# A change to a kernel

A Trainium2 kernel in raw Bass. Each change is traced through the code before it is run; then its result is given, and at the end why.

## The inputs

From the reference program:

~~~python
D_MODEL = 1024
BATCH = 1
SEQ = 256
DEPTH = 1
N_BRANCH = 4
BRANCH_W = D_MODEL // 2
DN_HEADS = 4
DN_DK = BRANCH_W // DN_HEADS
DN_DV = BRANCH_W // DN_HEADS
DN_CHUNK = 64
CONV_W = 4
GM_GROUPS = 4
GM_CH = BRANCH_W // GM_GROUPS
GM_CHUNK = 128
SW_HEADS = 8
SW_KV_HEADS = 2
SW_HD = BRANCH_W // SW_HEADS
SW_WINDOW = 128
SW_BLOCK = 128
MEM_LEN = 256
XM_HEADS = 4
XM_HD = BRANCH_W // XM_HEADS
EPS = 1e-6
NEG_INF = -1e30
IN_SPLITS = [
    3 * BRANCH_W,
    BRANCH_W,
    DN_HEADS,
    DN_HEADS,
    2 * BRANCH_W,
    BRANCH_W,
    SW_HEADS * SW_HD,
    SW_KV_HEADS * SW_HD,
    SW_KV_HEADS * SW_HD,
    BRANCH_W,
    XM_HEADS * XM_HD,
    BRANCH_W,
    N_BRANCH * D_MODEL,
]
D_IN = sum(IN_SPLITS)
DEPTH_2 = 2
N_MIXERS = 2
RMS_EPS = 1e-6
FFN_HIDDEN = 2816
Q_BLOCK = 128
NEG = -1e30
MLA_HEADS = 16
MLA_Q_LORA = 384
MLA_KV_LORA = 256
MLA_NOPE = 64
MLA_ROPE = 32
MLA_V = 64
ROPE_THETA = 10000.0
NSA_HEADS = 16
NSA_GROUPS = 4
NSA_QK = 64
NSA_V = 64
def setup_inputs(seed=0):
    out = dict(first_inputs(seed))
    for name, value in second_inputs(seed + 1).items():
        if name != "x":
            out[name + "_2"] = value
    return out
def setup_inputs(seed=0):
    import zlib
    import numpy as np
    out = dict(_drawn_inputs(seed))
    spreads = {}
    factors = {'norm_mem': 5.956,
     'sinks': 6.086,
     'ffn_norm_a_2': 8.0,
     'mix_norm_2': 8.0,
     'ffn_norm_b_2': 8.0,
     'final_norm_2': 32.648,
     'mla_q_norm_2': 8.0,
     'mla_kv_norm_2': 8.0,
     'nsa_cmp_pos_k_2': 22.44,
     'nsa_cmp_pos_v_2': 30.912,
     'rel_bias_2': 4.884}
    for name, (base, spread) in spreads.items():
        noise = np.random.default_rng([zlib.crc32(name.encode()), seed]).standard_normal(out[name].shape)
        drawn = base * np.exp(spread * noise) if base else spread * noise
        out[name] = __import__('jax').numpy.asarray(drawn.astype(out[name].dtype))
    for name, factor in factors.items():
        out[name] = (out[name] * factor).astype(out[name].dtype)
    return out
~~~

## The kernel

This version passes the check below. Parts that the changes do not touch are left out, as marked.

~~~python
import numpy as np
from contextlib import ExitStack
import concourse.bass as bass
from concourse import mybir
F32 = mybir.dt.float32
F32R = mybir.dt.float32r
ALU = mybir.AluOpType
ACT = mybir.ActivationFunctionType
AX = mybir.AxisListType
P = 128
S = 256
TT = S // P
D = 1024
KC = D // P
TW = 2048
CW = TW // KC
SLOTS = 3
EPS = 1e-6
# ... lines 19 to 22 left out
NBR = 4
# ... lines 24 to 44 left out
        for half in range(2):
# ... lines 46 to 60 left out
PLAN = plan()
USED = {"ba": KC * P, "ng": KC * P, "uq0": 1536, "uq1": 1536, "uq2": 1536, "uq3": 1536}
TILE = {n: i for i, n in enumerate(PLAN)}
# ... lines 64 to 101 left out
    half = MLA_R // 2
# ... lines 103 to 174 left out
    last = np.concatenate([win_m[:, 512:640], np.zeros((D, 64), np.float32), rope, rope[:, 16:],
                           rope[:, :16]], axis=1)
# ... lines 177 to 217 left out
def build(nc, A, out):
    ctx = ExitStack()
    with ctx:
# ... lines 221 to 228 left out
        xs = sb("xs", [P, TT, D])
# ... lines 230 to 236 left out
        with nc.sbuf_tensor("scr_a", [P, 2048], F32), nc.sbuf_tensor("nt_y", [P, 2, KC, S], F32R) as nt_y, \
                nc.sbuf_tensor("scr_b", [P, 3072], F32), nc.sbuf_tensor("nt_m", [P, 2, KC, S], F32R) as nt_m:
# ... lines 239 to 246 left out
        ps = [ctx.enter_context(nc.psum_tensor(f"ps{i}", [P, 512], F32)) for i in range(4)]
# ... lines 248 to 260 left out
        ident, upto, before, ones = (c_(n, P) for n in ("ident", "upto", "before", "ones"))
        causal, window = c_("causal", 256), c_("window", 256)
        used_small = [0]
        def tiny(w):
            used_small[0] += w
            assert used_small[0] <= 1000
            return small[:, used_small[0] - w:used_small[0]]
        def r3(ap, a):
            return ap.rearrange("p (a b) -> p a b", a=a)
# ... lines 270 to 281 left out
        mg = carve(scr, [("sg", 2048), ("prod", 2048), ("m", 2048), ("o", 2048), ("post", 1024)])
# ... lines 283 to 296 left out
        def s_(name):
            if name not in sems:
                sems[name] = ctx.enter_context(nc.semaphore(name))
            return sems[name]
        raw_here = [s_(f"raw_here{i}") for i in range(SLOTS)]
        w_high, w_low, w_used = s_("w_high"), s_("w_low"), s_("w_used")
# ... lines 303 to 307 left out
        def split_high(act, t, i=None):
            act.wait_ge(raw_here[t % SLOTS], val(16 * (t // SLOTS + 1), by(i, 16)))
            if t >= SLOTS:
                act.wait_ge(w_used, val(t - SLOTS + 1, by(i, SLOTS)))
            n = TW if i is not None else USED.get(PLAN[t], TW)
            nc.scalar.activation(high[t % SLOTS][:, 0:n], raw[t % SLOTS][:, 0:n], ACT.Copy).then_inc(w_high, 1)
        def split_low(dve, t, i=None):
            dve.wait_ge(w_high, val(t + 1, by(i, SLOTS)))
            n = TW if i is not None else USED.get(PLAN[t], TW)
            nc.vector.tensor_tensor(low[t % SLOTS][:, 0:n], raw[t % SLOTS][:, 0:n],
                                    high[t % SLOTS][:, 0:n].bitcast(F32), ALU.subtract).then_inc(w_low, 1)
# ... lines 319 to 322 left out
        class Chain:
            def __init__(self, eng, name):
                self.eng, self.sem, self.n = eng, s_(name), 0
# ... lines 326 to 333 left out
        as3 = lambda ap, n: ap.rearrange("p (t c) -> p t c", t=n)
        NTM, NTY = (nt_m[:, 0], nt_m[:, 1]), (nt_y[:, 0], nt_y[:, 1])
        TURNS = {
# ... lines 337 to 353 left out
        def pe_turn(pe, name, waits={}):
# ... lines 355 to 363 left out
        def act_turn(act, name, banks=slice(None)):
            _, _, gain, high_, _ = TURNS[name]
# ... lines 366 to 376 left out
        def dve_turn(dve, name, banks=slice(None)):
            _, _, gain, high_, low_ = TURNS[name]
            for b, count, chunks in turn_banks(name)[banks]:
                dve.wait_ge(turn_high, count)
                if gain is None:
                    n = len(chunks)
                    last = nc.vector.tensor_tensor(low_[:, 2 * b:2 * b + n, :], r3(turn_bank(name, b)[:, 0:256 * n], n),
                                                   high_[:, 2 * b:2 * b + n, :].bitcast(F32), ALU.subtract)
                else:
                    for c in chunks:
                        at = 256 * (c - 2 * b)
                        last = nc.vector.scalar_tensor_tensor(
                            out=low_[:, c, :], in0=ps[b][:, at:at + 256], scalar=vcol(gain, c),
                            in1=high_[:, c, :].bitcast(F32), op0=ALU.mult, op1=ALU.subtract)
                last.then_inc(turn_low, 1)
        def turn_done(name):
            return turn_at[name] + len(turn_banks(name))
        x_ready = s_("x_ready")
        UPDATES = ["post", "ffn0", "mla", "ffn1", "ffn2", "nsa", "ffn3"]
        NORM_OF = {"f0": "post", "mx0": "ffn0", "f1": "mla", "f2": "ffn1", "mx1": "ffn2", "f3": "nsa",
                   "final": "ffn3"}
        PARTS = 4
        def updated(name, part=PARTS - 1):
# ... lines 400 to 405 stand in the diff
        SPREAD = ["f0", "f1", "f2", "mx1", "f3"]
        norm_src = {"mem": scr[:, 0:TT * D].rearrange("p (t c) -> p t c", t=TT)}
        norm_ss = {n: tiny(TT) for n in NORMS}
        norm_ms = {n: tiny(TT) for n in NORMS}
        norm_rs = {n: tiny(TT) for n in NORMS}
        half_rs = {n: tiny(TT) for n in LATE}
        power = tiny(16)
# ... lines 413 to 419 stand in the diff
            src = norm_src.get(name, x)
            for t in tiles:
                if name == "mem":
                    act.wait_ge(mem_here[t], 16)
# ... lines 424 to 430 stand in the diff
            n = NORMS.index(name)
            for t in tiles:
                pool.wait_ge(norm_sum, TT * n + t + 1)
                nc.gpsimd.tensor_scalar(norm_ms[name][:, t:t + 1], norm_ss[name][:, t:t + 1], 1.0 / D, EPS, ALU.mult,
                                        ALU.add).then_inc(norm_mean, 1)
                pool.wait_ge(norm_mean, TT * n + t + 1)
                nc.gpsimd.tensor_tensor(norm_rs[name][:, t:t + 1], norm_ms[name][:, t:t + 1], power[:, 0:1],
                                        ALU.pow).then_inc(norm_root, 1)
        def root_here(eng, name, t=TT - 1):
            eng.wait_ge(norm_root, TT * NORMS.index(name) + t + 1)
        def dve_norm(dve, name):
            src = norm_src.get(name, x)
            for t in range(TT):
                root_here(dve, name, t)
                nc.vector.tensor_scalar(xs[:, t, :], src[:, t, :], norm_rs[name][:, t:t + 1], None, ALU.mult)\
# ... lines 446 to 468 left out
        def pe_late_turn(pe, name, t, chunks, part):
            pe.wait_ge(x_ready, updated(NORM_OF[name], part))
            for c in chunks:
                ins = nc.tensor.transpose(late_bank(name, c)[:, P * t:P * t + P], x[:, t, P * c:P * c + P], ident)
                if t == TT - 1 and c % 2:
                    ins.then_inc(late_turned, 1)
        def pe_late_turn_both(pe, name, part):
            for t in range(TT):
                pe_late_turn(pe, name, t, (2 * part, 2 * part + 1), part)
# ... lines 478 to 484 left out
        def dve_late_turn(dve, name, chunks):
            for c in chunks:
                dve.wait_ge(late_high, pair_at(name, c))
                nc.vector.scalar_tensor_tensor(out=ntl[:, c, :], in0=late_bank(name, c), scalar=vcol(LATE_GAIN[name], c),
                                               in1=nth[:, c, :].bitcast(F32), op0=ALU.mult,
                                               op1=ALU.subtract).then_inc(late_low, 1)
# ... lines 491 to 507 left out
        def act_late_root(act, name):
            n = SPREAD.index(name)
            act.wait_ge(late_spread, n + 1)
            nc.scalar.activation(root_row[:, :], ps[0][:, 0:S], ACT.Copy).then_inc(late_root, 1)
        def root_row_here(eng, name):
            eng.wait_ge(late_root, SPREAD.index(name) + 1)
        root_two = root_row[:, :].unsqueeze(1).broadcast_to([P, 2, S])
        def split_product(out_, stat, mov, first, last):
            nc.tensor.matmul(out_, stat[0], mov[0], start=first, stop=False, skip_group_check=True)
            nc.tensor.matmul(out_, stat[0], mov[1], start=False, stop=False, skip_group_check=True)
            return nc.tensor.matmul(out_, stat[1], mov[0], start=False, stop=last, skip_group_check=True)
        def slot(t, k, w):
            return [h[t % SLOTS][:, 0:k * w].rearrange("p (k w) -> p k w", k=k) for h in (high, low)]
        def weights_here(pe, t, i=None):
            pe.wait_ge(w_low, val(t + 1, by(i, SLOTS)))
# ... lines 523 to 528 left out
        def by_feature(out_, wt, col, act_, ks, k0=0, pe=None, after=None):
# ... lines 530 to 542 left out
        def by_token(out_, wt, col, n, act_, ks, t, k0=0, pe=None, after=None):
# ... lines 544 to 548 left out
        NT_ = (nth, ntl)
        def pe_plain(pe, name, kind, after=None, acts=NT_):
            t, out_ = TILE[name], ps[bank_of(name)]
            weights_here(pe, t)
            if UNIT[name] >= 2:
                pe.wait_ge(bank_done[UNIT[name] % 2], plain_free(name))
            if kind == "F":
                for j in range(2):
                    last = by_feature(out_[:, S * j:S * j + S], slot(t, KC, CW), P * j, acts, KC, 0, pe,
                                      None if j else after)
            elif kind == "T":
                for j in range(TT):
                    last = by_token(out_[:, CW * j:CW * j + CW], slot(t, KC, CW), 0, CW, acts, KC, j, 0, pe,
                                    None if j else after)
            elif kind == "FT":
                by_feature(out_[:, 0:S], slot(t, KC, CW), 0, NT_, KC)
                for j in range(TT):
                    last = by_token(out_[:, S + P * j:S + P * j + P], slot(t, KC, CW), P, P, NT_, KC, j)
            elif kind == "TF":
                for j in range(TT):
                    by_token(out_[:, P * j:P * j + P], slot(t, KC, CW), 0, P, NT_, KC, j, 0, pe,
                             None if j else after)
                last = by_feature(out_[:, S:2 * S], slot(t, KC, CW), P, NT_, KC)
            else:
                last = by_feature(out_[:, 0:S], slot(t, KC, P), 0, NT_, KC)
            last.then_inc(w_used, 1)
        def pe_half(pe, name, kind, j):
            t, out_ = TILE[name], ps[bank_of(name)]
# ... lines 577 to 585 left out
        def pe_first_feature(pe, name, norm):
            t, out_ = TILE[name], ps[bank_of(name)]
# ... lines 588 to 611 left out
        def read_bank(eng, name):
            eng.wait_ge(w_used, TILE[name] + 1)
            return ps[bank_of(name)]
        def bank_read(name, ins):
            ins.then_inc(bank_done[UNIT[name] % 2], 1)
        def wait_bank(eng, name):
            eng.wait_ge(bank_done[UNIT[name] % 2], UNIT[name] // 2 + 1)
# ... lines 619 to 676 left out
        def pe_y_out(pe, y, first):
            name = Y_OUT[y]
            t, out_, acts = TILE[name], ps[bank_of(name)], TURNS[y][3:5]
# ... lines 680 to 683 left out
            def part(j, ks):
# ... lines 685 to 697 left out
        def pe_units(pe, first, n, lead, ready, fill=None, y=None):
# ... lines 699 to 786 left out
        def dve_units(dve, ch, first, n, evac, lead, sinks=False, y=None):
            for a in range(first, first + n + 4):
                if a == first + 2:
                    lead()
                if a < first + n:
# ... lines 792 to 809 left out
                    elif u["scale"] is None:
                        ins = nc.vector.tensor_tensor(at_nm[r], at_mx[r], q_negscale, ALU.mult)
# ... lines 812 to 829 left out
        def rep(ap, n):
            return ap.unsqueeze(1).broadcast_to([ap.shape[0], n, ap.shape[1]])
# ... lines 832 to 834 left out
        def zeroed_here(eng, name):
            eng.wait_ge(zeroed, ZEROED.index(name) + 1)
        def mixer_root_here(eng, name):
            eng.wait_ge(mixer_root, MIXERS.index(name) + 1)
# ... lines 839 to 843 left out
        def act_step(act, name):
            if TILE[name] + 2 < NT:
                split_high(act, TILE[name] + 2)
        def dve_step(dve, name):
            if TILE[name] + 2 < NT:
                split_low(dve, TILE[name] + 2)
# ... lines 850 to 917 left out
        def pe_ffn(pe, f, follow=None):
            tb = TILE[f"f{f}g0"]
            n0 = FT * f
            name = f"f{f}"
            def first_gate():
                weights_here(pe, tb)
                if f:
                    pe.wait_ge(ff_gsum, n0)
# ... lines 926 to 932 stand in the diff
                        nc.tensor.matmul(ps[4 + j][:, S:2 * S], w[1][:, k, P * j:P * j + P], nth[:, k, :],
                                         start=k == 0, stop=False, skip_group_check=True)
                def wide(j, ks):
                    for k in ks:
                        pe.wait_ge(late_low, late_at(name, k))
                        last = nc.tensor.matmul(r3(ps[4 + j], 2), w[0][:, k, P * j:P * j + P], nt[:, :, k, :],
                                                start=False, stop=k == KC - 1, skip_group_check=True)
                    return last
# ... lines 941 to 947 stand in the diff
                if before_:
                    wait_bank(pe, before_[1])
                narrow_(1 - j0, range(ready))
                wide(j0, range(ready))
                wide(1 - j0, range(ready))
                narrow_(j0, range(ready, KC))
                narrow_(1 - j0, range(ready, KC))
                wide(j0, range(ready, KC))
                last = wide(1 - j0, range(ready, KC))
                last.then_inc(w_used, 1)
            def gate(t, c, i=None):
                weights_here(pe, t, i)
                pe.wait_ge(ff_gsum, val(c, by(i, 1)))
                for j in range(2):
                    last = by_feature_wide(ps[4 + j], slot(t, KC, CW), P * j)
                last.then_inc(w_used, 1)
            def up(t, c, i=None):
# ... lines 965 to 969 left out
                last.then_inc(w_used, 1)
            def down(t, c, i=None, first=False):
# ... lines 972 to 981 left out
                last.then_inc(w_used, 1)
            def last_down(t, c):
# ... lines 984 to 997 left out
                last.then_inc(w_used, 1)
# ... lines 999 to 1018 left out
        def act_ffn(act, f, follow=None):
            tb = TILE[f"f{f}g0"]
            n0 = FT * f
            def gate_cross(t, c, i=None):
                act.wait_ge(w_used, val(t + 1, by(i, SLOTS)))
                if c > 0:
                    act.wait_ge(ff_h, val(c, by(i, 1)))
                nc.scalar.activation(r3(ff["sg"], 2), halves(gate_ps)[1], ACT.Copy).then_inc(ff_gcross, 1)
            def up_cross(t, c, i=None):
                act.wait_ge(w_used, val(t + 1, by(i, SLOTS)))
                if c > 0:
                    act.wait_ge(ff_h, val(c, by(i, 1)))
                nc.scalar.activation(r3(ff["u"], 2), halves(up_ps)[1], ACT.Copy).then_inc(ff_ucross, 1)
# ... lines 1032 to 1034 left out
            def rounded(t_down_before, c, i=None):
                act.wait_ge(ff_h, val(c + 1, by(i, 1)))
                if t_down_before is not None:
                    act.wait_ge(w_used, val(t_down_before + 1, by(i, SLOTS)))
                nc.scalar.activation(hth[:, :, :], r3(ff["h"], 2), ACT.Copy).then_inc(ff_hhigh, 1)
# ... lines 1040 to 1072 left out
            nc.scalar.activation(hth_last, r3(ff["h"], 2), ACT.Copy).then_inc(ff_hhigh, 1)
# ... lines 1074 to 1081 left out
        def dve_ffn(dve, f, follow=None):
            tb = TILE[f"f{f}g0"]
            n0 = FT * f
            def gate_sum(c, i=None):
# ... lines 1086 to 1088 left out
                nc.vector.tensor_tensor(r3(ff["g"], 2), halves(gate_ps)[0], r3(ff["sg"], 2), ALU.add).then_inc(ff_gsum, 1)
# ... lines 1090 to 1092 left out
            def up_sum(c, i=None):
                dve.wait_ge(ff_ucross, val(c + 1, by(i, 1)))
                nc.vector.tensor_tensor(r3(ff["u"], 2), halves(up_ps)[0], r3(ff["u"], 2), ALU.add).then_inc(ff_usum, 1)
# ... lines 1096 to 1105 left out
            def update(q):
# ... lines 1107 to 1109 left out
                else:
                    dve.wait_ge(w_used, tb + 3 * FT)
                xo = x[:, tt, 512 * half:512 * half + 512]
                nc.vector.scalar_tensor_tensor(out=xo, in0=ps[2 * tt + half][:, :],
                                               scalar=half_rs[f"f{f}"][:, tt:tt + 1], in1=xo, op0=ALU.mult,
                                               op1=ALU.add).then_inc(x_ready, 1)
# ... lines 1116 to 1148 left out
            nc.vector.tensor_tensor(htl_last, r3(ff["h"], 2), hth_last.bitcast(F32), ALU.subtract).then_inc(ff_hlow, 1)
# ... lines 1150 to 1152 left out
            update(2)
            if follow:
                dve_late_turn(dve, follow, range(0, 2))
            update(3)
            if follow:
                dve_late_turn(dve, follow, range(2, KC))
            if tb + 3 * FT + 1 < NT:
                split_low(dve, tb + 3 * FT + 1)
# ... lines 1161 to 1167 stand in the diff
                pe.wait_ge(w_low, val(t + 1, by(i, 6)))
                q = 4 * n + 2 * half + g
                if q >= 2:
                    pe.wait_ge(mg_sig, val(q - 1, by(i, 4)))
                for j in range(2):
                    last = by_feature(ps[4 + g][:, S * j:S * j + S], slot(t, KC, CW), P * j, NT_, KC)
                last.then_inc(w_used, 1)
        def pe_merge_up(pe, n, half, i=None):
            t = MB + 6 * n + 3 * half + 2
            pe.wait_ge(w_low, val(t + 1, by(i, 6)))
            u = 2 * (2 * n + half)
            if u >= 2:
                pe.wait_ge(mg_mul, val(u, by(i, 4)))
            ys = (yth[:, n, :, :], ytl[:, n, :, :]) if i is None else \
                tuple(y[:, bass.ds(i + n, 1), :, :].rearrange("p o k s -> p (o k) s") for y in (yth, ytl))
            for c in range(4):
                last = by_feature(ps[c // 2][:, S * (c % 2):S * (c % 2) + S], slot(t, 4, 512), P * c, ys, 4)
            last.then_inc(w_used, 1)
        first = [late[:, 2048:3072], dn["tok"][:, 0:1024]]
        def pe_first_gate(pe, half, g):
# ... lines 1188 to 1191 left out
            last.then_inc(w_used, 1)
        def pe_first_up(pe, half, b):
# ... lines 1194 to 1198 left out
            if b:
                last.then_inc(w_used, 1)
        def act_first_gate(act, half, g):
            act.wait_ge(w_used, TILE[FIRST[half][g]] + 1)
            nc.scalar.activation(first[half][:, 512 * g:512 * g + 512], ps[4 + g][:, :], ACT.Sigmoid)\
                .then_inc(mg_sig, 1)
        def dve_first_up(dve, half):
            dve.wait_ge(w_used, TILE[FIRST_UP[half]] + 1)
            for b in range(2):
                dve.wait_ge(mg_sig, 2 * half + b + 1)
                c = slice(512 * b, 512 * b + 512)
                nc.vector.tensor_tensor(first[half][:, c], ps[6 + b][:, :], first[half][:, c], ALU.mult)\
                    .then_inc(mg_mul, 1)
        def act_merge_half(act, n, half, i=None):
            for g in range(2):
                t = MB + 6 * n + 3 * half + g
                merge_split_high(act, t + 2, i)
                act.wait_ge(w_used, val(t + 1, by(i, 6)))
                act.wait_ge(mg_mul, val(4 * (n - 1) + 2 * half + g + 1, by(i, 4)))
                nc.scalar.activation(mg["sg"][:, 1024 * half + 512 * g:1024 * half + 512 * g + 512],
                                     ps[4 + g][:, :], ACT.Sigmoid).then_inc(mg_sig, 1)
            merge_split_high(act, MB + 6 * n + 3 * half + 4, i)
        def merge_split_high(act, t, i):
            act.wait_ge(raw_here[t % SLOTS], val(16 * (t // SLOTS + 1), by(i, 32)))
            act.wait_ge(w_used, val(t - SLOTS + 1, by(i, 6)))
            nc.scalar.activation(high[t % SLOTS][:], raw[t % SLOTS][:], ACT.Copy).then_inc(w_high, 1)
        def merge_split_low(dve, t, i):
            dve.wait_ge(w_high, val(t + 1, by(i, 6)))
            nc.vector.tensor_tensor(low[t % SLOTS][:], raw[t % SLOTS][:], high[t % SLOTS][:].bitcast(F32),
                                    ALU.subtract).then_inc(w_low, 1)
        def dve_merge_half(dve, n, half, i=None):
            t = MB + 6 * n + 3 * half
            merge_split_low(dve, t + 2, i)
            merge_split_low(dve, t + 3, i)
            merge_split_low(dve, t + 4, i)
            dve.wait_ge(w_used, val(t + 3, by(i, 6)))
            for b in range(2):
                q = 4 * n + 2 * half + b
                c = slice(1024 * half + 512 * b, 1024 * half + 512 * b + 512)
                dve.wait_ge(mg_sig, val(q + 1, by(i, 4)))
                if n > 1:
                    dve.wait_ge(mg_add, val(4 * (n - 2) + 2 * half + b + 1, by(i, 4)))
                nc.vector.tensor_tensor(mg["prod"][:, c], ps[b][:, :], mg["sg"][:, c], ALU.mult)\
                    .then_inc(mg_mul, 1)
                dve.wait_ge(mg_mul, val(q + 1, by(i, 4)))
                old = mg["m"][:, c] if n > 1 else first[half][:, 512 * b:512 * b + 512]
                nc.vector.tensor_tensor(mg["m"][:, c], old, mg["prod"][:, c], ALU.add).then_inc(mg_add, 1)
# ... lines 1246 to 1249 left out
        def uq_here(eng, j, b):
            if b:
                eng.wait_ge(w_used, TILE[f"uq{j}"] + 1)
# ... lines 1253 to 1292 left out
        def _(sp):
# ... lines 1294 to 1314 left out
            for q in range(PARTS):
                c = slice(512 * (q % 2), 512 * (q % 2) + 512)
                sp.wait_ge(norm_scaled, TT * len(SCALED) + q + 1)
                sp.dma_start(out[:, q // 2, c], xs[:, q // 2, c]).then_inc(out_written, 16)
            sp.wait_ge(out_written, 16 * PARTS)
        @block.gpsimd
        def _(pool):
            nc.gpsimd.memset(power, -0.5).then_inc(setup_done, 1)
# ... lines 1323 to 1329 left out
            pool.dma_start(xs[:, 1, 0:LEVELS * P], A["level"]).then_inc(dn_level, 16)
            pool.wait_ge(gm_sum, TT)
            nc.gpsimd.tensor_scalar(gm_ms, gm_ss, 1.0 / BW, EPS, ALU.mult, ALU.add).then_inc(mixer_mean, 1)
            pool.wait_ge(mixer_mean, 1)
            nc.gpsimd.tensor_tensor(gm_rs, gm_ms, power[:, 0:TT], ALU.pow).then_inc(mixer_root, 1)
            pool.wait_ge(gm_low, 1)
            nc.gpsimd.memset(cin[:, :, 0:3], 0.0).then_inc(zeroed, 1)
            pool.wait_ge(dn_sum, 2)
            nc.gpsimd.tensor_scalar(d_ms, d_ss, 1.0, EPS, ALU.mult, ALU.add).then_inc(mixer_mean, 1)
            pool.wait_ge(mixer_mean, 2)
            nc.gpsimd.tensor_tensor(d_rs, d_ms, power, ALU.pow).then_inc(mixer_root, 1)
            pool.wait_ge(dn_osum, 1)
            nc.gpsimd.tensor_scalar(d_om, d_os, 1.0 / P, EPS, ALU.mult, ALU.add).then_inc(mixer_mean, 1)
            pool.wait_ge(mixer_mean, 3)
# ... lines 1344 to 1354 stand in the diff
            nc.gpsimd.tensor_tensor(m_rs, m_ms, power[:, 0:4], ALU.pow).then_inc(ml_rs, 1)
            pool.wait_ge(ml_rs, 1)
            for n, root in enumerate([norm_rs["mx0"][:, t:t + 1] for t in range(TT)]
                                     + [m_rs[:, TT + t:TT + t + 1] for t in range(TT)]):
                nc.gpsimd.tensor_scalar(m_diag[:, n, :], ident, root, 1.0, ALU.mult, ALU.mult).then_inc(ml_diag, 1)
            pool.wait_ge(ml_kr, 1)
            pool.dma_start(mk_[64:96, :, :], rep(mlc["kr"][64:96, S:2 * S], MLA_H)).then_inc(ml_krd, 16)
            pool_late_root(pool, "f1")
            pool.wait_ge(x_ready, updated("mla"))
# ... lines 1364 to 1368 left out
            nc.gpsimd.memset(ns["ks"], 0.0).then_inc(zeroed, 1)
# ... lines 1370 to 1384 left out
            nc.gpsimd.memset(xs[:, 0, :], 0.0).then_inc(zeroed, 1)
# ... lines 1386 to 1388 left out
            pool.dma_start(scr[:, 4096:4096 + D], A["final"]).then_inc(mg_post, 16)
            for t in range(TT):
                pool.wait_ge(squared, final_squared + 2 * t + 2)
                nc.gpsimd.tensor_tensor(norm_ss["final"][:, t:t + 1], final_ss[:, 2 * t:2 * t + 1],
                                        final_ss[:, 2 * t + 1:2 * t + 2], ALU.add).then_inc(norm_sum, 1)
                pool_norm(pool, "final", (t,))
        @block.scalar
        def _(act):
# ... lines 1397 to 1405 left out
            for b in range(4):
                c = slice(512 * b, 512 * b + 512)
                act.wait_ge(raw_here[0] if b == 3 else first_here[b], 16)
                nc.scalar.activation(high[0][:, c], raw[0][:, c], ACT.Copy).then_inc(w_high if b == 3 else first_high, 1)
# ... lines 1410 to 1448 left out
            for t in range(TT):
                nc.scalar.activation(gm["sq"][:, 512 * t:512 * t + 512], gm["v"][:, 512 * t:512 * t + 512],
                                     ACT.Square, accum_out=gm_ss[:, t:t + 1]).then_inc(gm_sum, 1)
# ... lines 1452 to 1457 left out
            nc.scalar.activation(yth[:, 1], r3(gm["sq"], 4), ACT.Copy).then_inc(gm_high, 1)
# ... lines 1459 to 1486 left out
            for c in range(2 * DN_H):
                last = nc.scalar.activation(dn["cin"][:, 1024 + P * c:1024 + P * c + P], tok[:, 1, c, :], ACT.Square,
                                            accum_out=d_ss[:, 8 + c:9 + c])
# ... lines 1490 to 1498 left out
            for n, (_, dst, b) in enumerate(DN_TURNS):
                if n % 2 == 0:
                    act.wait_ge(dn_fm, n + 1)
                    nc.scalar.activation(dst, ps[b][:, :], ACT.Copy).then_inc(dn_fa, 1)
# ... lines 1503 to 1505 left out
            def z_silu(j):
                name = f"dnz{j}"
                bank_read(name, nc.scalar.activation(as3(d_sz, TT)[:, :, CW * j:CW * j + CW],
                                                     r3(read_bank(act, name), TT), ACT.Silu))
            for l in range(1, LEVELS):
                for b in range(2):
                    act.wait_ge(dn_p, 2 * l + b + 1)
                    nc.scalar.activation(d_P[:, 512 * b:512 * b + 512], ps[b][:, :], ACT.Copy).then_inc(dn_pc, 1)
                if l == 3:
                    act_step(act, "dnz0")
            act.wait_ge(dn_u, 2)
            nc.scalar.activation(d_wt, ps[2][:, :], ACT.Copy).then_inc(dn_wc, 1)
            z_silu(0)
            act_step(act, "dnz1")
            act.wait_ge(dn_o0, 2)
            nc.scalar.activation(d_S, ps[6][:, :], ACT.Copy).then_inc(dn_sc, 1)
            z_silu(1)
            act_step(act, FIRST_UP[1])
            act_merge_half(act, 1, 0)
# ... lines 1525 to 1545 stand in the diff
            for j in range(3):
                name = f"mlain{j}"
                act_step(act, name)
                bank = read_bank(act, name)
                for c in (2 * j, 2 * j + 1):
                    src = bank[:, S * (c % 2):S * (c % 2) + S]
                    if c < 3:
                        nc.scalar.activation(ch_[:, c, :], src, ACT.Copy, scale=vcol("qn", c))
                    elif c < 5:
                        nc.scalar.activation(m_kv[:, c - 3, :], src, ACT.Copy, scale=vcol("kvn", c - 3))
                    if c < 5:
                        last = nc.scalar.activation(m_sq[:, c, :], src, ACT.Square)
                last.then_inc(ml_chigh, 1)
            for j in range(4):
                act_step(act, f"uq{j}")
                if j == 2:
                    act.wait_ge(ml_kvm, 1)
                    nc.scalar.activation(ch_[:, 3:5, :], m_kvn, ACT.Copy).then_inc(ml_kvhigh, 1)
# ... lines 1564 to 1568 left out
                if j == 1:
                    act.wait_ge(ml_spread, 1)
                    nc.scalar.activation(m_rows, ps[7][:, :], ACT.Copy).then_inc(ml_rows, 1)
            act_step(act, "uk")
            act.wait_ge(w_used, TILE["uk"] + 1)
# ... lines 1574 to 1577 left out
            nc.scalar.activation(as3(ml["v"], TT)[:, 0, 0:512], ps[2][:, :], ACT.Copy).then_inc(ml_va, 1)
            def act_v():
                act.wait_ge(ml_v, 3)
                nc.scalar.activation(as3(ml["v"], TT)[:, 1, 0:512], ps[4][:, :], ACT.Copy).then_inc(ml_va, 1)
# ... lines 1582 to 1621 left out
            for q in range(PARTS):
                act.wait_ge(x_ready, updated("ffn3", q))
                nc.scalar.activation(xs[:, q // 2, 512 * (q % 2):512 * (q % 2) + 512],
                                     x[:, q // 2, 512 * (q % 2):512 * (q % 2) + 512], ACT.Square,
                                     accum_out=final_ss[:, q:q + 1]).then_inc(squared, 1)
        @block.vector
        def _(dve):
# ... lines 1629 to 1709 left out
            for j in range(6):
# ... lines 1711 to 1726 left out
                for tap in range(1, 4):
                    for c in (2 * j, 2 * j + 1):
                        w = vcol("conv", 12 * tap + c)
                        ins = nc.vector.scalar_tensor_tensor(out=cact[:, c, :], in0=cin[:, c, tap:tap + S],
# ... lines 1731 to 1750 left out
            nc.vector.tensor_tensor(d_dm, d_gc[:, 8:16], d_gc[:, 0:8], ALU.subtract).then_inc(dn_gcd, 1)
# ... lines 1752 to 1796 left out
            def mask_level(l):
                for b in range(2):
# ... lines 1799 to 1801 left out
                    nc.vector.tensor_tensor(r3(d_Lms[l % 2][:, c], 4), r3(d_L[:, c], 4),
                                            rep(d_level[:, l, :], 4), ALU.mult).then_inc(dn_lm, 1)
# ... lines 1804 to 1809 left out
            for b in range(2):
                dve.wait_ge(dn_p, b + 1)
                nc.vector.tensor_tensor(r3(d_T[:, 512 * b:512 * b + 512], 4), rep(ident, 4), r3(ps[b][:, :], 4),
                                        ALU.subtract).then_inc(dn_t, 1)
# ... lines 1814 to 1833 left out
            nc.vector.tensor_tensor(d_vn, d_u[:, 512:1024], ps[7][:, :], ALU.subtract).then_inc(dn_vnd, 1)
# ... lines 1835 to 1840 left out
            nc.vector.tensor_reduce(d_os, r3(d_P, PAIRS), AX.X, ALU.add).then_inc(dn_osum, 1)
            dve_step(dve, FIRST_UP[1])
            dve_first_up(dve, 1)
            mixer_root_here(dve, "dn_out")
            ch.link(nc.vector.tensor_tensor(r3(o, PAIRS), r3(o, PAIRS), bc(d_or, P), ALU.mult))
            ch.link(nc.vector.tensor_tensor(r3(o, PAIRS), r3(o, PAIRS), rep(rowof("onorm", P), PAIRS), ALU.mult))
            wait_bank(dve, "dnz0")
            wait_bank(dve, "dnz1")
            nc.vector.tensor_tensor(o, o, d_sz, ALU.mult).then_inc(dn_out, 1)
# ... lines 1850 to 1885 stand in the diff
                ch.link(nc.vector.tensor_tensor(r3(a, n)[64:128], r3(bank, n)[64:128], rep(rope_[64:128], n),
                                                ALU.mult))
                return nc.vector.tensor_tensor(dst, r3(a, n)[64:96], r3(a, n)[96:128], ALU.add)
            for j in range(2):
                name = f"mlain{j}"
                dve_step(dve, name)
                dve.wait_ge(ml_chigh, j + 1)
                for c in range(2 * j, min(2 * j + 2, 3)):
                    src = ps[bank_of(name)][:, S * (c % 2):S * (c % 2) + S]
                    last = nc.vector.scalar_tensor_tensor(out=cl_[:, c, :], in0=src, scalar=vcol("qn", c),
                                                          in1=ch_[:, c, :].bitcast(F32), op0=ALU.mult,
                                                          op1=ALU.subtract)
                bank_read(name, last)
            dve_step(dve, "mlain2")
# ... lines 1900 to 1902 left out
            for j in range(4):
                dve_step(dve, f"uq{j}")
                for b in range(2):
# ... lines 1906 to 1910 left out
                    if j + b == 0:
# ... lines 1912 to 1914 left out
                        for n, width in enumerate((MLA_QL, MLA_KVL)):
                            c = slice(TT * n, TT * n + TT)
                            nc.vector.scalar_tensor_tensor(out=m_ms[:, c], in0=ps[6][:, c], scalar=1.0 / width,
                                                           in1=m_e, op0=ALU.mult, op1=ALU.add).then_inc(ml_ms, 1)
                if j == 1:
                    dve.wait_ge(ml_rows, 1)
                    nc.vector.tensor_tensor(m_kvn, m_kv, rep(m_rows[:, S:2 * S], 2), ALU.mult).then_inc(ml_kvm, 1)
# ... lines 1922 to 1931 left out
            dve.wait_ge(w_used, TILE["uk"] + 1)
# ... lines 1933 to 1936 left out
            nc.vector.tensor_copy(as3(ml["v"], TT)[:, 0, 512:1024], ps[3][:, :]).then_inc(ml_vd, 1)
            def dve_v():
                dve.wait_ge(w_used, TILE["uv"] + 1)
                nc.vector.tensor_copy(as3(ml["v"], TT)[:, 1, 512:1024], ps[5][:, :]).then_inc(ml_vd, 1)
            dve_units(dve, ch, MLA0, MLA_H, attention_evac(as3(ml["y"], TT), MLA0, MLA_V), dve_v, y="mly")
            dve_step(dve, "uv")
            def add_to_x(norm, names):
                for j, name in enumerate(names):
# ... lines 1945 to 1950 left out
                    nc.vector.tensor_copy(mark_col, one_col).then_inc(x_ready, 1)
# ... lines 1952 to 1955 left out
            dve.wait_ge(late_diag, TT * (SPREAD.index("mx1") + 1))
            for m, name in enumerate(("nkc", "nvc")):
# ... lines 1958 to 1961 left out
                for g in range(2):
                    c = slice(64 * g, 64 * g + 64)
                    nc.vector.tensor_tensor(dst[0:64, g], src[c], root_two[c], ALU.mult)
                    ins = nc.vector.tensor_tensor(dst[64:128, g, :, 0:S - 1], src[c, :, 1:S], root_two[c, :, 1:S],
# ... lines 1966 to 1976 left out
            def double_keys(name, dst):
                for o_, i_, c in doubled(dst, read_bank(dve, name), NSA_G):
                    ins = nc.vector.tensor_tensor(o_, i_, root_two[c], ALU.mult)
# ... lines 1980 to 2061 left out
        def _(pe):
            pe.wait_ge(ident_here, 32)
            pe_norm(pe, "mem")
            w, out_ = slot(0, KC, CW), ps[bank_of("mk0")]
# ... lines 2066 to 2152 left out
            for n, (src, _, b) in enumerate(DN_TURNS):
                if n == 1:
                    pe.wait_ge(dn_diff, PAIRS)
                if n == 4:
                    pe.wait_ge(mg_mul, 2)
# ... lines 2158 to 2171 left out
            def z_chunks(name, chunks):
                w, out_ = slot(TILE[name], KC, CW), ps[bank_of(name)]
# ... lines 2174 to 2180 left out
            for l in range(LEVELS):
                if l:
# ... lines 2183 to 2186 left out
                    if l == LEVELS - 1:
                        last.then_inc(w_used, 1)
# ... lines 2189 to 2226 left out
            z_chunks("dnz1", range(KC, 2 * KC)).then_inc(w_used, 1)
# ... lines 2228 to 2239 left out
            last.then_inc(dn_o1, 1)
            pe_first_up(pe, 1, 1)
            wait_bank(pe, "dnz0")
            wait_bank(pe, "dnz1")
            pe_merge_gates(pe, 1, 0)
            pe_merge_up(pe, 1, 0)
            pe.wait_ge(dn_out, 1)
            pe_turn(pe, "ya")
# ... lines 2248 to 2262 stand in the diff
            pe_plain(pe, "mlain2", "F")
            wait_bank(pe, "mlain0")
            wait_bank(pe, "mlain1")
            C_ = (ch_, cl_)
            for j in range(4):
                t = TILE[f"uq{j}"]
                weights_here(pe, t)
                for b in range(2):
# ... lines 2271 to 2273 left out
                    for c in range(2):
                        last = by_feature(ps[2 * (j % 2) + b][:, S * c:S * c + S], slot(t, 3, 512), P * (2 * b + c),
                                          C_, 3)
                    last.then_inc(w_used if b else ml_q, 1)
# ... lines 2278 to 2299 left out
            last.then_inc(w_used, 1)
# ... lines 2301 to 2311 left out
            def rest_of_v():
                v_part(2, ps[4]).then_inc(ml_v, 1)
                v_part(3, ps[5]).then_inc(w_used, 1)
# ... lines 2315 to 2408 left out
~~~

## The check

Each version is built for the chip and then run in the instruction-level simulator with its race detector on. The run must end, and the outputs must be finite and agree with the reference within bounds. A version can fail by a data race, a semaphore race, a deadlock, NaN or inf, wrong values, a read of memory that it has not written, or a refusal by the build. The simulator fills memory that was never written with NaN and refuses most reads of bytes that still belong to an earlier tile.

## Change 1, to the kernel above

~~~diff
--- before.py
+++ after.py
@@ -400,6 +400,8 @@
             return PARTS * UPDATES.index(name) + part + 1
         def by_rows(name):
             return NORM_OF[name].startswith("ffn")
+        def first_tokens_first(name):
+            return by_rows(name) or name == "f0"
         NORMS = ["mem", "pre", "post", "f0", "mx0", "f1", "f2", "mx1", "f3", "final"]
         SCALED = ["mem", "pre"]
         LATE = ["f0", "mx0", "f1", "f2", "mx1", "f3"]
@@ -413,7 +415,7 @@
         one_col = tiny(1)
         mark_col = tiny(1)
         final_ss, final_squared = tiny(PARTS), 4
-        post_ss, squared = tiny(TT * 4), s_("squared")
+        post_ss, squared = tiny(TT * 2), s_("squared")
         norm_sum, norm_mean, norm_root, norm_scaled = (s_(n) for n in ("norm_sum", "norm_mean", "norm_root",
                                                                       "norm_scaled"))
         def act_norm(act, name, tiles=range(TT)):
@@ -424,7 +426,8 @@
                 if name == "pre":
                     act.wait_ge(x_here, 16)
                 if name in NORM_OF:
-                    act.wait_ge(x_ready, updated(NORM_OF[name], 2 + t if by_rows(name) else PARTS - 1))
+                    act.wait_ge(x_ready, updated(NORM_OF[name], 2 * t + 1 if name == "f0" else 2 + t if by_rows(name)
+                                                 else PARTS - 1))
                 nc.scalar.activation(xs[:, t, :], src[:, t, :], ACT.Square,
                                      accum_out=norm_ss[name][:, t:t + 1]).then_inc(norm_sum, 1)
         def pool_norm(pool, name, tiles=range(TT)):
@@ -926,7 +929,7 @@
                 w = slot(tb, KC, CW)
                 before_ = {"f0": ("out2", "out3"), "f1": ("mlao2", "mlao3"), "f3": ("nsao2", "nsao3")}.get(name)
                 j0 = bank_of(before_[0]) - 4 if before_ else 0
-                ready = 4 if by_rows(name) else 6
+                ready = 4 if first_tokens_first(name) else 6
                 def narrow_(j, ks):
                     for k in ks:
                         pe.wait_ge(late_high, pair_at(name, k))
@@ -941,7 +944,7 @@
                 if before_:
                     wait_bank(pe, before_[0])
                 narrow_(j0, range(ready))
-                if by_rows(name):
+                if first_tokens_first(name):
                     pe_late_turn(pe, name, 1, range(4, KC), 3)
                 else:
                     pe_late_turn_both(pe, name, 3)
@@ -1161,7 +1164,24 @@
         mg_sig, mg_mul, mg_add, mg_high, mg_low, mg_post = (
             s_("mg_" + n) for n in ("sig", "mul", "add", "high", "low", "post"))
         MB = TILE[f"gate{BRANCH[1]}00"] - 6
-        MERGED = [(0, 4, 1), (4, 6, 2), (6, 8, 3)]
+        MERGED = [(0, 4), (4, 6), (6, 8)]
+        OUT_BANKS = (4, 5, 6, 7)
+        mg_first_tokens = s_("mg_first_tokens")
+        def act_merged(act, n):
+            a, b = MERGED[n]
+            act.wait_ge(mg_add, 4 * (NBR - 1) - 2 + n)
+            nc.scalar.activation(NTM[0][:, a:b, :], r3(mg["m"][:, S * a:S * b], b - a), ACT.Copy).then_inc(mg_high, 1)
+        def dve_merged(dve, n):
+            a, b = MERGED[n]
+            dve.wait_ge(mg_high, n + 1)
+            nc.vector.tensor_tensor(NTM[1][:, a:b, :], r3(mg["m"][:, S * a:S * b], b - a),
+                                    NTM[0][:, a:b, :].bitcast(F32), ALU.subtract).then_inc(mg_low, 1)
+        def pe_out(pe, j, t, ks):
+            w, out_ = slot(TILE[f"out{j}"], KC, CW), ps[OUT_BANKS[2 * (j // 2) + t]][:, CW * (j % 2):CW * (j % 2) + CW]
+            for k in ks:
+                last = split_product(out_, [a[:, k, P * t:P * t + P] for a in NTM], [v[:, k, :] for v in w],
+                                     j % 2 + k == 0, k == KC - 1)
+            return last
         def pe_merge_gates(pe, n, half, i=None):
             for g in range(2):
                 t = MB + 6 * n + 3 * half + g
@@ -1344,11 +1364,11 @@
             nc.gpsimd.tensor_tensor(d_or, d_om, power[:, 0:PAIRS], ALU.pow).then_inc(mixer_root, 1)
             pool.wait_ge(turn_low, turn_done("ya"))
             pool.dma_start(mg["post"], A["post"]).then_inc(mg_post, 16)
-            pool.wait_ge(norm_sum, TT * (NORMS.index("post") + 1))
-            nc.gpsimd.tensor_scalar(norm_ms["post"], norm_ss["post"], 1.0 / D, EPS, ALU.mult, ALU.add)\
-                .then_inc(norm_mean, TT)
-            pool.wait_ge(norm_mean, TT * (NORMS.index("post") + 1))
-            nc.gpsimd.tensor_tensor(norm_rs["post"], norm_ms["post"], power[:, 0:TT], ALU.pow).then_inc(norm_root, TT)
+            for t in range(TT):
+                pool.wait_ge(squared, TT + t + 1)
+                nc.gpsimd.tensor_tensor(norm_ss["post"][:, t:t + 1], post_ss[:, 2 * t:2 * t + 1],
+                                        post_ss[:, 2 * t + 1:2 * t + 2], ALU.add).then_inc(norm_sum, 1)
+                pool_norm(pool, "post", (t,))
             pool_late_root(pool, "f0")
             pool_norm(pool, "mx0")
             pool.wait_ge(ml_ms, 2)
@@ -1525,21 +1545,28 @@
             act.wait_ge(mg_add, 2)
             act_turn(act, "ya")
             act_merge_half(act, 1, 1)
-            with act.Fori(0, NBR - 2) as i:
+            with act.Fori(0, NBR - 3) as i:
                 for half in range(2):
                     act_merge_half(act, 2, half, i)
-            for n, (a, b, _) in enumerate(MERGED):
-                act.wait_ge(mg_add, 4 * (NBR - 1) - 2 + n)
-                nc.scalar.activation(NTM[0][:, a:b, :], r3(mg["m"][:, S * a:S * b], b - a), ACT.Copy)\
-                    .then_inc(mg_high, 1)
-            for j in range(4):
-                name = f"out{j}"
-                act_step(act, name)
-                o = r3(read_bank(act, name), TT)
-                for t in range(TT):
-                    last = nc.scalar.activation(xs[:, t, CW * j:CW * j + CW], o[:, t, :], ACT.Square,
-                                                accum_out=post_ss[:, 4 * t + j:4 * t + j + 1])
-                last.then_inc(squared, 1)
+            act_merge_half(act, 3, 0)
+            act_merged(act, 0)
+            act_merge_half(act, 3, 1)
+            act_merged(act, 1)
+            act_merged(act, 2)
+            def out_squares(pair_, t):
+                nc.scalar.activation(xs[:, t, 512 * pair_:512 * pair_ + 512], ps[OUT_BANKS[2 * pair_ + t]][:, :], ACT.Square,
+                                     accum_out=post_ss[:, 2 * t + pair_:2 * t + pair_ + 1]).then_inc(squared, 1)
+            act_step(act, "out0")
+            act_step(act, "out1")
+            act.wait_ge(w_used, TILE["out1"] + 1)
+            for t in range(TT):
+                out_squares(0, t)
+            act_step(act, "out2")
+            act.wait_ge(mg_first_tokens, 1)
+            out_squares(1, 0)
+            act_step(act, "out3")
+            act.wait_ge(w_used, TILE["out3"] + 1)
+            out_squares(1, 1)
             act_late_turn(act, "f0", range(KC))
             act_norm(act, "f0")
             act_ffn(act, 0, "mx0")
@@ -1850,36 +1877,37 @@
             dve_merge_half(dve, 1, 0)
             dve_turn(dve, "ya")
             dve_merge_half(dve, 1, 1)
-            with dve.Fori(0, NBR - 2) as i:
+            with dve.Fori(0, NBR - 3) as i:
                 for half in range(2):
                     dve_merge_half(dve, 2, half, i)
-            for n, (a, b, _) in enumerate(MERGED):
-                dve.wait_ge(mg_high, n + 1)
-                nc.vector.tensor_tensor(NTM[1][:, a:b, :], r3(mg["m"][:, S * a:S * b], b - a),
-                                        NTM[0][:, a:b, :].bitcast(F32), ALU.subtract).then_inc(mg_low, 1)
+            dve_merge_half(dve, 3, 0)
+            dve_merged(dve, 0)
+            dve_merge_half(dve, 3, 1)
+            dve_merged(dve, 1)
+            dve_merged(dve, 2)
             dve.wait_ge(mg_post, 16)
-            for j in range(4):
-                name = f"out{j}"
-                dve_step(dve, name)
-                dve.wait_ge(squared, j + 1)
-                if j == 3:
-                    nc.vector.tensor_reduce(norm_ss["post"], r3(post_ss, TT), AX.X, ALU.add).then_inc(norm_sum, TT)
-                c = slice(CW * j, CW * j + CW)
-                bank_read(name, nc.vector.tensor_tensor(as3(mg["o"], TT)[:, :, c], r3(read_bank(dve, name), TT),
-                                                        rep(mg["post"][:, c], TT), ALU.mult))
-            wait_bank(dve, "out2")
-            wait_bank(dve, "out3")
-            root_here(dve, "post")
-            for j in range(PARTS):
-                c = slice(CW * j, CW * j + CW)
-                for t in range(TT):
-                    last = nc.vector.scalar_tensor_tensor(out=x[:, t, c], in0=as3(mg["o"], TT)[:, t, c],
-                                                          scalar=norm_rs["post"][:, t:t + 1], in1=x[:, t, c],
-                                                          op0=ALU.mult, op1=ALU.add)
-                last.then_inc(x_ready, 1)
-                if j:
-                    dve_late_turn(dve, "f0", (j - 1,))
-            dve_late_turn(dve, "f0", range(3, KC))
+            def out_gain(pair_, t):
+                c = slice(512 * pair_, 512 * pair_ + 512)
+                dve.wait_ge(squared, TT * pair_ + t + 1)
+                bank_read(f"out{2 * pair_ + t}", nc.vector.tensor_tensor(
+                    as3(mg["o"], TT)[:, t, c], ps[OUT_BANKS[2 * pair_ + t]][:, :], mg["post"][:, c], ALU.mult))
+            dve_step(dve, "out0")
+            dve_step(dve, "out1")
+            for t in range(TT):
+                out_gain(0, t)
+            dve_step(dve, "out2")
+            for t in range(TT):
+                out_gain(1, t)
+                wait_bank(dve, f"out{t}")
+                wait_bank(dve, f"out{2 + t}")
+                root_here(dve, "post", t)
+                for half in range(2):
+                    c = slice(512 * half, 512 * half + 512)
+                    nc.vector.scalar_tensor_tensor(out=x[:, t, c], in0=as3(mg["o"], TT)[:, t, c],
+                                                   scalar=norm_rs["post"][:, t:t + 1], in1=x[:, t, c],
+                                                   op0=ALU.mult, op1=ALU.add).then_inc(x_ready, 1)
+            dve_late_turn(dve, "f0", range(KC))
+            dve_step(dve, "out3")
             dve_ffn(dve, 0, "mx0")
             def rotate(bank, n, dst):
                 a = mrot[:, 0:n * S]
@@ -2248,15 +2276,39 @@
             pe_merge_gates(pe, 1, 1)
             pe_merge_up(pe, 1, 1)
             pe.wait_ge(turn_low, turn_done("ya"))
-            with pe.Fori(0, NBR - 2) as i:
+            with pe.Fori(0, NBR - 3) as i:
                 for half in range(2):
                     pe_merge_gates(pe, 2, half, i)
                     pe_merge_up(pe, 2, half, i)
+            for half in range(2):
+                pe_merge_gates(pe, 3, half)
+                pe_merge_up(pe, 3, half)
             pe.wait_ge(mg_sig, 4 * NBR)
-            for j in range(4):
-                pe_plain(pe, f"out{j}", "T", {a: (mg_low, n) for a, _, n in MERGED} if j == 0 else None, NTM)
-            for part in range(PARTS - 1):
-                pe_late_turn_both(pe, "f0", part)
+            pe.wait_ge(mg_low, 1)
+            for j in range(2):
+                weights_here(pe, TILE[f"out{j}"])
+                for t in range(TT):
+                    pe_out(pe, j, t, range(4))
+            pe.wait_ge(mg_low, 2)
+            for j in range(2):
+                for t in range(TT):
+                    pe_out(pe, j, t, range(4, 6))
+                    if j + t == 0:
+                        pe.wait_ge(mg_low, 3)
+                    last = pe_out(pe, j, t, range(6, KC))
+                last.then_inc(w_used, 1)
+            pe.wait_ge(mg_mul, 4 * NBR)
+            for t in range(TT):
+                for j in (2, 3):
+                    weights_here(pe, TILE[f"out{j}"])
+                    last = pe_out(pe, j, t, range(KC))
+                    if t:
+                        last.then_inc(w_used, 1)
+                if t == 0:
+                    last.then_inc(mg_first_tokens, 1)
+            pe_late_turn(pe, "f0", 0, range(4), 0)
+            pe_late_turn(pe, "f0", 0, range(4, KC), 1)
+            pe_late_turn(pe, "f0", 1, range(4), 2)
             pe_ffn(pe, 0, "mx0")
             pe_first_feature(pe, "mlain0", "mx0")
             pe_plain(pe, "mlain1", "F")
~~~

### Trace

**Step 1. The hunks in order.**
- `first_tokens_first` is true for the by-rows norms and for "f0".
- `post_ss` shrinks from 8 to 4 columns. `act_norm` waits `x_ready` at part `2*t+1` for "f0".
- `pe_ffn` uses `ready = 4` and a one-tile late turn for "f0".
- `MERGED` becomes pairs. New: `OUT_BANKS = (4,5,6,7)`, semaphore `mg_first_tokens`, helpers `act_merged`, `dve_merged`, `pe_out`.
- Pool sums `post_ss` per tile and runs `pool_norm("post",(t,))`.
- ACT, DVE and PE loops go from `NBR - 2` to `NBR - 3` trips; branch 3 is unrolled, with merged splits between its halves.
- ACT squares by bank (pair, t); DVE gains and updates x token tile first; PE interleaves out0/out1 by k and out2/out3 by t, then turns f0 by tile.

**Step 2. Loop trips.** `Fori(0, 1)` runs i=0 with base n=2, then n=3 is static. With i absent, `ys` is `yth[:, n, :, :]`, and `t = MB+18+3*half+g`. The counts continue: `mg_sig` ends at 4 (first gates) + 12 = 16, `mg_mul` at 4 + 12 = 16, `mg_add` at 12. All agree with `4 * NBR` and `4*(NBR-1)`. The SP loop is left out; its slot releases come from counts that keep their totals and tile order.

**Step 3. Does the early split deadlock?** `act_merged(0)` waits `mg_add >= 10`. DVE adds for (3,0) bring 8 to 10. They need `w_used` of the up tile MB+20, whose low half DVE splits in the same half (t+2). ACT issued the highs for MB+20, +21 and +22 before reaching `act_merged`. Nothing there needs ACT's half (3,1). `dve_merged(0)` waits `mg_high` 1, given by that activation. ACT then splits MB+23, MB+24 (out0) and MB+25 (out1); the last waits `w_used >= MB+23`, meaning both gates of half 1. `act_merged(1)` and `(2)` wait 11 and 12, from DVE's (3,1). The graph moves forward.

**Step 4. Is m final where it is read?** Range (0,4) is columns 0..1023, half 0, final at 10. (4,6) is 1024..1535, final at 11. (6,8) is final at 12. NTM is `nt_m`, while half 1 of branch 3 reads `nth/ntl` and `yth/ytl[3]`. The declarations of those are left out, so an alias with `nt_m` cannot be settled; nothing printed shows one.

**Step 5. Output accumulation.** `pe_out` for j=0, t=0 starts at k=0 in bank 4, j=0, t=1 in bank 5. For j=1, `j % 2 + k == 0` is false, so columns 256..511 begin without a start flag. The Trainium skill's page on PSUM says a first matmul clears the bits of the whole 2 KiB bank, and a later matmul without the flag overwrites where the bit is clear. Both j=0 groups start before any j=1 matmul, so j=1 overwrites and then adds. The j=0 bits set in columns 0..255 persist for k=4..7, since no second start enters bank 4 or 5. Pair 1 does the same in bank 6, then in bank 7. No partial sum is lost.

**Step 6. Are banks 4..7 free?** Banks 4 and 5 were last read by sigmoids; `pe.wait_ge(mg_sig, 4 * NBR)` closes that. Banks 6 and 7 were read by `dve_first_up` (mg_mul 4) and dn work, all before; `pe.wait_ge(mg_mul, 4 * NBR)` stands before the pair-1 matmuls. It also covers banks 0 and 1 before the late turns.

**Step 7. Weight slots.** out2's high needs `w_used >= TILE[out0]`; out3's needs out0 used; f0g0's needs out1; the next needs out2. PE increments out0 after its t=1 full sum, then out1; out2 and out3 increment only at t=1, in tile order. DVE performs `dve_step` for out0 and out1 before its first `out_gain`, so `weights_here(out2)` and `(out3)` are met. Can `act_step("out1")` hang? It needs out0 used, which needs `mg_low` 3, and `dve_merged(2)` precedes `dve_step("out0")`. It is met.

**Step 8. Squares and gains.** `squared` goes 1 (bank 4), 2 (bank 5), 3 (bank 6), 4 (bank 7). ACT reads 4 and 5 after `w_used` out1, 6 after `mg_first_tokens`, 7 after `w_used` out3. DVE waits `TT*pair_ + t + 1`, the matching count, so ACT and DVE never share a bank. While ACT reads bank 6, PE writes bank 7. The final norm still starts after `final_squared = 4`.

**Step 9. Post norm on Pool.** t=0 waits `squared >= 3`, so columns 0 and 1 of `post_ss` exist; t=1 waits 4, columns 2 and 3. Every column is written before it is read. `norm_sum` was 4 after mem and pre; Pool adds 5 and 6. Could ACT's f0 sums meet Pool's wait for 6? ACT's `act_norm("f0")` follows its late turn, which needs PE turns of t=1, which need `x_ready` 3, which follows `root_here(dve, "post", 1)`. That is after `norm_root` 6, so the increments are ordered.

**Step 10. x update.** The t=0 update reads `mg["o"]` written under out0 and out2, and waits for both; t=1 uses out1 and out3. Bank-done increments stay in the order out0, out1, out2, out3 on DVE, one each, so unit counts hold. `x_ready` 1..4 means (t0,h0), (t0,h1), (t1,h0), (t1,h1). PE turns use parts 0, 1, 2 and then 3 with matching 512-column chunks. `late_turned` still increments at t=1 for c = 1, 3, 5, 7. `act_norm` waits 2 and 4, whole rows.

**Step 11. pe_ffn for f0.** Before the last turn, `narrow_(j0, range(4))` needs `late_high` of two pairs; both are turned with part 2. `wait_bank(out2)` precedes it. Whichever of banks 4 and 5 j0 names, DVE's gains for both pair-0 banks precede out2's gain in its FIFO. The up banks 6 and 7 come after `wait_bank(out3)`. The bodies of `act_late_turn` and `pair_at` are left out, but f0's pair order is unchanged.

**Step 12. Moved `dve_step("out3")`.** It makes the low half of f0g0+1. The first gate needs only f0g0, made at `dve_step("out2")`. DVE's late turn waits on ACT, and ACT's path before it needs w_used out3 and `raw_here`, neither depending on that low half. No cycle forms.

**Step 13. Weighing.** No printed line leads to a fault. The riskiest new access is the early write of NTM during branch 3, closed for its data by `act.wait_ge(mg_add, 4 * (NBR - 1) - 2 + n)`. Next are the writes into banks 6 and 7, closed by `pe.wait_ge(mg_mul, 4 * NBR)`. What remains is hidden aliasing and the hidden SP code. The forecast is that the version will pass.

Verdict before the run: it passes the check (chance of passing: 85 in 100).

### Result

The version passed the check. It also gave the right result on a Trainium2 chip.

## Why change 1 passed

A near version failed with a semaphore race:

~~~text
SemaphoreRace: Pool (I-161) waits for semaphore $113 norm_sum >= 6, which can be met by Activation (I-806) (incremented it to 6) and also by Pool (I-159) (incremented it to 7): on hardware the wait may pass after either.
~~~

From that version to this one:

~~~diff
--- before.py
+++ after.py
@@ -1568,7 +1568,6 @@
             act.wait_ge(w_used, TILE["out3"] + 1)
             out_squares(1, 1)
-            act_norm(act, "f0", (0,))
             act_late_turn(act, "f0", range(KC))
-            act_norm(act, "f0", (1,))
+            act_norm(act, "f0")
             act_ffn(act, 0, "mx0")
             for j in range(3):
~~~

The place most easily broken is `norm_sum`, which Pool and ACT both increment. After "mem" and "pre" it stands at 4. Pool's two post sums make it 5 and 6, and `pool_norm` for t=1 waits `norm_sum >= 6`.

ACT's first "f0" square waits only for `updated("post", 1)`, that is `x_ready >= 2`. DVE gives that after `root_here(dve, "post", 0)`, so that wait alone does not order ACT behind Pool's second post sum.

The guard is position: `act_late_turn(act, "f0", range(KC))` stands before `act_norm(act, "f0")`. The late turn needs PE's transposes of tile 1, whose signals follow `x_ready >= 3`. DVE gives 3 after `root_here(dve, "post", 1)`, so Pool's wait for 6 has already passed. The body of `act_late_turn` is not printed; its wait on `late_turned` is likely.

The near version put `act_norm(act, "f0", (0,))` ahead of the turn. Its message says that the wait for 6 could be met by Activation (to 6) or by Pool (to 7). I-159 is likely the post sum for t=1. Had the wait passed on ACT's increment, Pool could have read a sum not yet complete.

The rule behind the message: where each increment adds 1, as on `norm_sum` here, an increment that a wait does not count must be ordered after that wait or after the increments that the wait counts. The version shown passed the simulator and also gave the right result on a chip.

The trace in hindsight. Step 9 decided it: it asked whether ACT's f0 sums could meet Pool's wait for 6 and closed that through the tile 1 turns, `x_ready` 3 and `norm_root` 6, exactly the chain that the near version cut. Step 13 ranked the early NTM write and banks 6 and 7 as riskiest and did not name this one.

Step 4 left the aliasing of `nt_m` open, step 2 the SP loop, and steps 9 and 11 rest on the unprinted `act_late_turn`; step 11 also rests on `pair_at`, and step 6 on the unprinted `late_bank`. The pass settles these doubts for this version as far as the check and the one chip result reach.

To carry over. When a shared counting semaphore is split into per-tile increments from two engines, check that the later engine's first increment follows the earlier engine's last wait, or the increments that this wait counts. A path that orders only the first tile, as `x_ready >= 2` did here, is not enough.
